# A change to a kernel

A Trainium2 kernel in raw Bass. Each change is traced through the code before it is run; then its result is given, and at the end why.

## The inputs

From the reference program:

~~~python
D_MODEL = 1024
BATCH = 1
SEQ = 512
DEPTH = 2
GRID_W = 64
CTX_LEN = 256
HEAD_DIM = 64
GQA_Q_HEADS = 8
GQA_KV_HEADS = 2
GQA_GROUP = GQA_Q_HEADS // GQA_KV_HEADS
DIFF_HEADS = 4
DIFF_V_DIM = 2 * HEAD_DIM
CONV_CH = 512
CONV_WIDTH = 31
D_FF = -(-8 * D_MODEL // (3 * 256)) * 256
Q_BLOCK = 128
ROPE_THETA = 10000.0
EPS = 1e-6
ATTN_SCALE = HEAD_DIM ** -0.5
GQA_Q_W = GQA_Q_HEADS * HEAD_DIM
GQA_KV_W = GQA_KV_HEADS * HEAD_DIM
DIFF_QK_W = DIFF_HEADS * 2 * HEAD_DIM
DIFF_V_W = DIFF_HEADS * DIFF_V_DIM
CONV_IN_W = 2 * CONV_CH
IN_WIDTHS = (GQA_Q_W, GQA_KV_W, GQA_KV_W, DIFF_QK_W, DIFF_QK_W, DIFF_V_W, CONV_IN_W)
D_IN = sum(IN_WIDTHS)
IN_OFFSETS = tuple(int(v) for v in np.cumsum(IN_WIDTHS)[:-1])
N_BRANCH = 3
kernel_name = "hybrid_gqa_diffattn_conformer_prefix_dit"
~~~

The reference program's inputs, by name, type and shape:

~~~text
x: float32 [1, 512, 1024]
c: float32 [1, 1024]
ctx: float32 [1, 256, 1024]
c_ctx: float32 [1024]
w_mod: float32 [2, 1024, 6144]
b_mod: float32 [2, 6144]
g_norm1: float32 [2, 1024]
w_in: float32 [2, 1024, 3328]
w_gate: float32 [2, 1024, 3072]
b_gate: float32 [2, 3072]
g_q_gqa: float32 [2, 64]
g_k_gqa: float32 [2, 64]
g_q_diff: float32 [2, 64]
g_k_diff: float32 [2, 64]
lambda_q1: float32 [2, 64]
lambda_k1: float32 [2, 64]
lambda_q2: float32 [2, 64]
lambda_k2: float32 [2, 64]
g_subln: float32 [2, 128]
w_dw: float32 [2, 31, 512]
b_dw: float32 [2, 512]
g_conv_ln: float32 [2, 512]
b_conv_ln: float32 [2, 512]
w_a: float32 [2, 512, 1024]
w_b: float32 [2, 512, 1024]
w_c: float32 [2, 512, 1024]
w_out: float32 [2, 1024, 1024]
g_norm2: float32 [2, 1024]
w_ffn_in: float32 [2, 1024, 5632]
w_ffn_out: float32 [2, 2816, 1024]
~~~

## The kernel

This version passes the check below. Parts that the changes do not touch are left out, as marked.

~~~python
from contextlib import ExitStack, contextmanager
import math
import numpy as np
import concourse.bass as bass
from concourse import mybir
F32 = mybir.dt.float32
F32R = mybir.dt.float32r
ALU = mybir.AluOpType
ACT = mybir.ActivationFunctionType
AX_X = mybir.AxisListType.X
P = 128
D = 1024
# ... lines 13 to 15 left out
TOK = LAT + CTX
HEAD = 64
# ... lines 18 to 46 left out
MOD_GROUP = 256
# ... lines 48 to 65 left out
        self.n, self.loops, self.banks = {}, [], banks
    def at(self, name, off=0):
        v = self.n.get(name, 0) + off
        for i, per in self.loops:
            if per.get(name):
                v = i * per[name] + v
        return v
    def pair(self, name, off=0):
        return self.banks[name][self.n.get(name, 0) + off]
    def step(self, name, k=1):
        self.n[name] = self.n.get(name, 0) + k
# ... lines 77 to 110 left out
        for g, (_, n) in enumerate(GROUPS):
# ... lines 112 to 119 left out
def build(nc, xT, vecs, consts, wdw, w_mod, w_in, w_gate, w_br, w_out, w_fi, w_fo, out):
    x_next = nc.dram_tensor("x_next", (P, KC, LAT), F32).ap()
    with ExitStack() as ctx:
# ... lines 123 to 125 left out
        def S(name):
            if name not in sems:
                sems[name] = ctx.enter_context(nc.semaphore("s_" + name))
            return sems[name]
# ... lines 130 to 132 left out
        RB = sb("RB", [P, 2 * KC * TOK], F32R)
        WHI = sb("WHI", [P, SLOTS, KC * P], F32R)
        WLO = sb("WLO", [P, SLOTS, KC * P], F32R)
        STG = sb("STG", [P, STAGES, KC * P], F32)
        X = sb("X", [P, KC, TOK], F32)
# ... lines 138 to 140 left out
        T = sb("T", [P, TOK], F32)
# ... lines 142 to 147 left out
        SCX = sb("SCX", [P, 4 * KC + P - 4], F32R)
# ... lines 149 to 154 left out
        RLN = sb("RLN", [P, 2], F32)
        v4 = lambda t, o, a, b: t[:, o:o + a * b].rearrange("p (a b) -> p a b", b=b)
        cat = lambda t, k, n=TOK: v4(t, k * n, 1, n)[:, 0, :]
        QB = RB[:, 0:4 * TOK].rearrange("p (b s t) -> p b s t", b=2, s=2)
# ... lines 159 to 164 stand in the diff
        PAIR = RB[:, :].rearrange("p (i s t) -> p i s t", i=KC, s=2)
        HOME = [0, 3, 5, 1, 2, 4, 6, 7]
        MOD1 = MOD[:, :, :, :, :].rearrange("p l a k s -> p (l a k s)")
        MM = M[:, 0:KC * TOK].rearrange("p (k t) -> p k t", k=KC)
# ... lines 169 to 174 stand in the diff
        first = [g for i in range(MOD_FIRST // 2) for g in (i, i + MOD_FIRST // 2)]
        LAMS = U[:, 0:VECS - V_LAM]
        SCX4 = SCX[:, 0:4 * KC].rearrange("p (k s) -> p k s", s=4)
        SC = v4(G, 0, KC, 2)
# ... lines 179 to 182 left out
        acc = [ps("acc0", 512), ps("acc1", 512)]
        aux = [ps("aux0", 512), ps("aux1", 512)]
# ... lines 185 to 203 left out
        late = lambda j: j < 3
        pt = lambda j, g: PTS[g % 2 if late(j) else 0]
        def attention_items(l):
            return [(j, i, q, k0) for j in range(HEADS) for i, (q, k0, _) in enumerate(qtiles(l))]
# ... lines 208 to 272 left out
        banks = {"acc": [], "aux": []}
        at = {}
# ... lines 275 to 278 left out
        def _(sp):
            c = Counts(banks)
            def tile(src, n):
                t = c.at("tile")
                s = t % STAGES
                for h, (a, w) in enumerate(halves(n)):
# ... lines 285 to 288 left out
                    sp.dma_start(STG[:, s, a:a + w], src[:, a:a + w]).then_inc(S(f"w_load{s}_{h}"), 16)
# ... lines 290 to 297 left out
            sp.dma_start(X[:, :, :], xT).then_inc(S("x"), 16)
# ... lines 299 to 301 left out
            for l in range(DEPTH):
                for t in [0, 2, 1, 3, *range(4, 10)]:
                    tile(w_in[l, t], KC * P)
                    if l and t == 3:
                        sp.wait_ge(S("x_done"), l)
                        sp.dma_start(x_next, X[:, :, 0:LAT]).then_inc(S("saved"), 16)
# ... lines 308 to 313 left out
                for kind, b, j in merge_order(l):
# ... lines 315 to 321 left out
                    if kind == "branch" and (b, j) == (2, KC - 1):
                        sp.wait_ge(S("madd"), madds(l, 2, AHEAD[l][-1]))
                        sp.wait_ge(S("c_split"), CC * (l + 1))
                        if l == 0:
                            sp.dma_start(X[:, :, :], xT).then_inc(S("x"), 16)
                        else:
                            sp.wait_ge(S("saved"), 16)
                            sp.dma_start(X[:, :, 0:LAT], x_next).then_inc(S("x"), 16)
# ... lines 330 to 344 left out
            for j in range(KC):
                sp.wait_ge(S("x_out"), j + 1)
                sp.dma_start(out[:, j, :], X[:, j, 0:LAT]).then_inc(S("stored"), 16)
            sp.wait_ge(S("stored"), 16 * KC)
        @block.gpsimd
        def _(pool):
# ... lines 351 to 387 left out
        def _(pe):
# ... lines 389 to 392 left out
            def open_acc():
                b = 1 - (in_use[-1] if in_use else banks["acc"][-1][0] if banks["acc"] else 1)
                in_use.append(b)
                n = opened["acc"][b]
                opened["acc"][b] = n + 1
                pe.wait_ge(S(f"acc_free{b}"), n + 1)
                return acc[b]
            def close_acc(mm, b):
                mm.then_inc(S("acc_full"), 1)
                in_use.remove(b)
                banks["acc"].append((b, opened["acc"][b] - 1))
                c.step("acc")
            def open_aux(more=0):
# ... lines 406 to 408 left out
                pe.wait_ge(S(f"aux_free{b}"), n + 1)
                return aux[b]
            def close_aux(mm):
                mm.then_inc(S("aux_full"), 1)
# ... lines 413 to 415 left out
            def wait_free(kind, *uses):
                for u in uses:
                    b, n = banks[kind][u]
                    pe.wait_ge(S(f"{kind}_free{b}"), n + 2)
# ... lines 420 to 425 left out
            def tile(kn, moving, rngs, ready=None, between=None, name=None, where=None, gate=False):
                s = c.at("tile") % SLOTS
                where = where or (len(rngs) - 1, kn // 2)
                for n, (a, w) in enumerate(rngs):
                    dst = open_aux() if gate else open_acc()
                    for k in range(kn):
# ... lines 432 to 437 left out
                        mm = product(dst[:, 0:w], WHI[:, s, k * P:(k + 1) * P], WLO[:, s, k * P:(k + 1) * P],
# ... lines 439 to 446 left out
            def tile_pair(rngs, others, ready, name, other, sem="h_ready"):
# ... lines 448 to 450 left out
                for k in range(KC):
# ... lines 452 to 455 left out
                    for i, (dst, (a, w)) in enumerate([*zip(dsts, rngs), *zip(odsts, others)]):
                        s = (t + (i >= len(rngs))) % SLOTS
                        mm = product(dst[:, 0:w], WHI[:, s, k * P:(k + 1) * P], WLO[:, s, k * P:(k + 1) * P],
# ... lines 459 to 491 left out
            def tile_chunks(name, rngs):
                s = c.at("tile") % SLOTS
                for n, (a, w) in enumerate(rngs):
                    dst = open_acc()
                    for k in range(KC):
                        if n == 0 and k in (0, KC // 2):
                            wait_half(k // (KC // 2))
                        mm = product(dst[:, 0:w], WHI[:, s, k * P:(k + 1) * P], WLO[:, s, k * P:(k + 1) * P],
# ... lines 500 to 507 left out
            def mod_half(q):
# ... lines 509 to 513 left out
                for k in range(4):
                    if k % 2 == 0:
                        wait_half(k // 2)
                    for w in (WHI, WLO):
                        mm = nc.tensor.matmul(sco[0][:, row:row + MOD_GROUP], SCX[:, 4 * (4 * q + k):4 * (4 * q + k) + P],
                                              w[:, s, k * MOD_GROUP:(k + 1) * MOD_GROUP],
                                              start=(q == k == 0 and w is WHI), stop=(q == 1 and k == 3 and w is WLO))
                mm.then_inc(S("mod_full"), 1)
# ... lines 522 to 547 left out
            def scores(l, g, j, q, k0):
# ... lines 549 to 552 left out
                for a, w, o in ([(0, LAT, 0), (LAT, CTX, LAT)] if k0 == 0 else [(LAT, CTX, 0)]):
                    for n, (x, y) in enumerate(((0, 0), (0, 1), (1, 0))):
                        for m in range(2):
                            h = slice(m * HEAD, m * HEAD + HEAD)
                            mm = nc.tensor.matmul(sco[m][:, o:o + w], QB[h, j % 2, x, q:q + P], KB[h, kv, y, a:a + w],
                                                  start=n == 0, stop=n == 2)
                            if n == 2 and (k0 or a):
                                mm.then_inc(S(f"scored{m}"), 1)
                c.step("sc")
            def turn_probs(name, slot, k0):
                c.step("pn")
                pe.wait_ge(S("pn"), c.at("pn"))
                ks = list(range(k0, 6))
                for i, part in enumerate([ks[0:3], ks[3:6]] if k0 == 0 else [ks]):
# ... lines 567 to 571 left out
            def weigh(name, j, g, k0, turned):
                kv = kv_buffer(j)
                wait_free("aux", *turned)
                dst = open_acc()
                for k in range(k0, 6):
                    mm = product(dst[:, 0:256], VB[:, kv, 0, k, :], VB[:, kv, 1, k, :],
# ... lines 578 to 583 stand in the diff
                close_aux(nc.tensor.matmul(open_aux()[:, 0:256], ONES, OSQ, start=True, stop=True))
            def attention(l):
                items = attention_items(l)
                n = n_tok(l)
                parts = lambda k0: 2 if k0 == 0 else 1
# ... lines 589 to 591 left out
                def slot(j, s):
                    for _ in range(FILL[l, kind_of(j + 1)][s]):
# ... lines 594 to 598 left out
                    if s == ends["q"] + 1:
                        head_sums(0, n, (l, j + 1, "qs"), uses("q"))
                    if j + 1 >= 4 and s == ends["k"] + 1:
                        head_sums(1, TOK, (l, j + 1, "ks"), uses("k"))
                    if j + 1 >= 4 and s == ends["v"] + 1:
                        turn_v((l, j + 1, "vt"), uses("v"))
                scores(l, 0, *items[0][0:1], *items[0][2:4])
                for g, (j, i, q, k0) in enumerate(items):
                    if i == 0:
                        chunks = project(j + 1)
                    after = items[g + 1] if g + 1 < len(items) else None
# ... lines 610 to 613 left out
                    if j < 4:
                        turn_probs((l, g, 1), 2 * (g % 2) + 1, k0)
                    if g and items[g - 1][0] >= 4 and items[g - 1][1] % 2:
                        sub_sums((l, g - 1, "ss"), at[l, g - 1, "o"])
                    if i == 0:
# ... lines 619 to 629 stand in the diff
                    slot(j, 2 * i + 1)
                sub_sums((l, g, "ss"), at[l, g, "o"])
                at["attention", l] = dict(c.n)
            def norm_sums(n, src):
                for a, w in halves(n):
                    dst = open_acc()
                    close_acc(nc.tensor.matmul(dst[:, 0:w], ONES, src[:, a:a + w], start=True, stop=True), acc.index(dst))
            def norm(l, k, n):
                c.step("nsq", KC)
                if (l, k) == (0, 0):
                    c.step("nadd", KC)
                    pe.wait_ge(S("nadd"), c.at("nadd"))
                    norm_sums(n, T)
# ... lines 643 to 646 left out
                for dst, (a, w, _) in zip(dsts, norm_parts(n)):
                    nc.tensor.matmul(dst[:, 0:w], ONES, MM[:, 0, a:a + w], start=True, stop=False)
                pe.wait_ge(S("nsq"), c.at("nsq"))
                for i, (dst, (a, w, _)) in enumerate(zip(dsts, norm_parts(n))):
                    at["sums", l, k, i] = c.at("aux")
                    close_aux(nc.tensor.matmul(dst[:, 0:w], ONES, MM[:, KC - 1, a:a + w], start=False, stop=True))
            def first_rows(n):
# ... lines 654 to 656 left out
                for k in range(KC):
                    mm = nc.tensor.matmul(sco[0][0:2, 512 * (n % 2):512 * (n % 2) + MOD_GROUP], SC[:, k, :],
                                          FIRST[:, 2 * n + k // 4, k % 4 * MOD_GROUP:(k % 4 + 1) * MOD_GROUP],
                                          start=k == 0, stop=k == KC - 1)
                mm.then_inc(S("f_full"), 1)
# ... lines 662 to 759 left out
        def _(act):
# ... lines 761 to 774 left out
            def hi():
# ... lines 776 to 782 left out
                for h, (a, w) in enumerate(halves(n)):
                    act.wait_ge(S(f"w_load{g}_{h}"), t // STAGES * 16 + 16)
                    nc.scalar.activation(WHI[:, s, a:a + w], STG[:, g, a:a + w], ACT.Copy).then_inc(S("w_hi"), 1)
                split.step("tile")
            def fn(dst, src, f, sem=None, **kw):
                ins = nc.scalar.activation(dst, src, f, **kw)
                if sem:
                    ins.then_inc(S(sem), 1)
                return ins
            def exp_set():
                nc.scalar.preload_act_table_set("natural_log_exp_and_others")
            def take(use):
                act.wait_ge(S("acc_full"), use + 2)
                return banks["acc"][use][0]
            def take_aux(use):
                act.wait_ge(S("aux_full"), use + 1)
                return banks["aux"][use][0]
            def evac_norm(l, p, use, a, w, g, kind="acc"):
                b = take(use) if kind == "acc" else take_aux(use)
# ... lines 802 to 805 left out
            def norm_factor(name, n, is_q):
# ... lines 807 to 809 left out
                for i, (a, w) in enumerate(halves(n)):
                    u = at[name, i]
                    b = take_aux(u)
                    fn(R[:, a:a + w], aux[b][:, 0:w], ACT.Ln, scale=1.0 if is_q else 1.0 / HEAD,
                       bias=EC[:, 1:2] if is_q else EC[:, 0:1], sem=f"aux_free{b}")
                    act.wait_ge(S(f"aux_free{b}"), banks["aux"][u][1] + 2)
                fn(R[:, 0:n], R[:, 0:n], ACT.Exp, scale=-0.5, sem="rs")
            def normed_hi(dst, p, n):
                c.step("y")
                act.wait_ge(S("y"), c.at("y"))
                fn(dst[:, 0, 0:n], XG[:, p, 0:n], ACT.Copy, sem="qhi")
# ... lines 821 to 826 stand in the diff
                    fn(VB[:, kv, 0, 3 * i:3 * i + 3, :], v4(aux[b], 0, 3, P), ACT.Copy, sem="vhi")
            def evac_conv_a(l, ch, use, a, w):
                act.wait_ge(S("u_zero"), l + 1)
                b = take(use)
                ps_ = conv_pieces(a, w)
                for k, (s, o, m) in enumerate(ps_):
                    fn(U[:, ch * UW + PAD + o:ch * UW + PAD + o + m], acc[b][:, s - a:s - a + m], ACT.Copy,
                       sem=f"acc_free{b}" if k == len(ps_) - 1 else "ua")
            def exp(m, g, k0):
                slot = 2 * (g % 2) + m
                n = TOK if k0 == 0 else CTX
# ... lines 838 to 849 stand in the diff
                    kk = slice(3 * i, 3 * i + 3) if k0 == 0 else slice(4, 6)
                    m = 3 if k0 == 0 else 2
                    fn(dst[0][:, kk, col:col + P], v4(aux[b], 0, m, P), ACT.Copy, sem="pth")
            def sub_factor(l, g):
                u = at[l, g, "ss"]
                b = take_aux(u)
                o = ORS[:, g // 2 % 2, :]
                fn(o, aux[b][:, 0:256], ACT.Ln, scale=1.0 / P, bias=EC[:, 0:1], sem=f"aux_free{b}")
                act.wait_ge(S(f"aux_free{b}"), banks["aux"][u][1] + 2)
                fn(o, o, ACT.Exp, scale=-0.5, sem="orr")
            def evac_gate(l, b, j, use, dst, a, w):
                o = V_BGATE + 24 * l + 8 * b + j
                acc_ = b == 0
                bank = take(use) if acc_ else take_aux(use)
                fn(dst, (acc if acc_ else aux)[bank][:, 0:w], ACT.Identity, bias=V[:, o:o + 1],
                   sem=f"{'acc' if acc_ else 'aux'}_free{bank}")
            def branch_hi(l, k):
                if k >= 4:
                    act.wait_ge(S("od"), 4 * nb(0) * (l > 0) + (k - 3) * nb(l))
                fn(PAIR[:, HOME[k], 0, 0:n_tok(l)], X[:, k, 0:n_tok(l)], ACT.Copy, sem="bhi")
# ... lines 870 to 874 left out
            def attention(l):
                items = attention_items(l)
                n = n_tok(l)
                def slot(j, s):
# ... lines 879 to 897 left out
                    for t, r, done in ends[s]:
# ... lines 899 to 912 left out
                        else:
                            evac_copy(XS[:, 1, a:a + w], u, w)
                            if done:
                                act.wait_ge(S(f"acc_free{banks['acc'][u][0]}"), banks["acc"][u][1] + 2)
# ... lines 917 to 920 left out
                    if s == last["q"] + 1:
                        norm_factor((l, j, "qs"), n, True)
                    if j >= 4 and s == last["k"] + 1:
                        norm_factor((l, j, "ks"), TOK, False)
                    if j >= 4 and s == last["v"] + 1:
                        values_hi((l, j, "vt"), kv_buffer(j))
                exp(0, 0, 0)
                exp(1, 0, 0)
                for g, (j, i, q, k0) in enumerate(items):
                    after = items[g + 1] if g + 1 < len(items) else None
                    turned_hi((l, g, 0), pt(j, g), 0 if j < 4 else P * (i % 2), k0)
                    if after:
                        exp(0, g + 1, after[3])
                        exp(1, g + 1, after[3])
                    slot(j + 1, 2 * i)
# ... lines 936 to 946 stand in the diff
                        fn(OSQ, acc[b][:, 0:256], ACT.Square, sem=f"acc_free{b}")
                    if g and items[g - 1][0] >= 4 and items[g - 1][1] % 2:
                        sub_factor(l, g - 1)
                    if j >= 4:
# ... lines 951 to 953 left out
                    if j == HEADS - 1:
# ... lines 955 to 959 left out
                        if g == len(items) - 1:
# ... lines 961 to 964 left out
            def mod_row():
# ... lines 966 to 969 left out
                fn(MROW[g % 2], sco[0][0:4, 512 * (g % 2):512 * (g % 2) + MOD_GROUP], ACT.Copy, sem="mod_row")
                c.step("mod")
                c.step("modt", 2)
            def square(l, j, n):
                wait_read(act, c, "acc", *range(1, nr(l) + 1))
                fn(MM[:, j, 0:n], X[:, j, 0:n], ACT.Square, sem="nsq")
            def square_out(l, j, n):
                for i in range(nr(l)):
                    kind = "aux" if j else "acc"
                    b, before = banks[kind][at[(l, "out", j), i]]
                    act.wait_ge(S(f"{kind}_free{b}"), before + 2)
                fn(MM[:, j, 0:n], X[:, j, 0:n], ACT.Square, sem="nsq")
            gated = []
            def gate(l, b, j):
                for r, (a, w) in enumerate(ranges(l, False)):
                    if gated:
                        u = at[(*gated[-1], "br"), r]
                        act.wait_ge(S(f"acc_free{banks['acc'][u][0]}"), banks["acc"][u][1] + 2)
# ... lines 988 to 990 left out
                    fn(G[:, a:a + w], aux[bank][:, 0:w], ACT.Sigmoid, bias=V[:, o:o + 1], sem=f"aux_free{bank}")
# ... lines 992 to 1004 left out
            def conv_root(l):
                w0 = conv_width(l)
                for i, (a, w) in enumerate(conv_halves(l)):
                    u = at["conv", l, 1, i]
                    b_ = take(u)
                    fn(U[:, UW + a:UW + a + w], acc[b_][:, 0:w], ACT.Ln, scale=1.0 / CONV_CH, bias=EC[:, 0:1], sem=f"acc_free{b_}")
                    act.wait_ge(S(f"acc_free{b_}"), banks["acc"][u][1] + 2)
                fn(U[:, UW:UW + w0], U[:, UW:UW + w0], ACT.Exp, scale=-0.5, sem="lrs")
            def conv_out(l, ch):
# ... lines 1014 to 1019 left out
                for s, o, m in conv_pieces(0, n_tok(l)):
                    fn(like(l, PAIR[:, HOME[ch], 0, s:s + m]), XC_piece(l, ch, o, m), ACT.Copy, sem="chi")
            def merged_hi(l, k):
                act.wait_ge(S("madd"), madds(l, 2, k))
                fn(H[:, 0, k, 0:n_tok(l)], MM[:, k, 0:n_tok(l)], ACT.Copy, sem="mhi")
            def root_parts(l, k, n):
                for i, (a, w, _) in enumerate(norm_parts(n)):
                    u = at["sums", l, k, i]
                    b = take_aux(u)
                    fn(R[:, a:a + w], aux[b][:, 0:w], ACT.Ln, scale=1.0 / D, bias=EC[:, 0:1], sem=f"aux_free{b}")
                    act.wait_ge(S(f"aux_free{b}"), banks["aux"][u][1] + 2)
                    fn(R[:, a:a + w], R[:, a:a + w], ACT.Exp, scale=-0.5, sem="nrs")
            def norm_root(n):
                for i, (a, w) in enumerate(halves(n)):
                    b = wait_acc()
                    fn(R[:, a:a + w], acc[b][:, 0:w], ACT.Ln, scale=1.0 / D, bias=EC[:, 0:1], sem=f"acc_free{b}")
                    act.wait_ge(S(f"acc_free{b}"), c.pair("acc", -1)[1] + 2)
# ... lines 1037 to 1043 left out
            def norm(l, k, n):
# ... lines 1045 to 1057 left out
                for j in range(1, KC):
# ... lines 1059 to 1065 left out
                    fn(H[:, 0, j, 0:n], MM[:, j, 0:n], ACT.Copy, sem="nhi")
# ... lines 1067 to 1079 left out
            fn(SCX4[:, :, 0:2], SC[:, :, :], ACT.Copy, sem="scx_hi")
# ... lines 1081 to 1084 left out
            def first_row(n):
# ... lines 1086 to 1088 left out
                fn(FROW[n % 2], sco[0][0:2, 512 * (n % 2):512 * (n % 2) + MOD_GROUP], ACT.Copy, sem="f_row")
# ... lines 1090 to 1092 left out
            for j in range(KC):
                fn(MM[:, j, :], X[:, j, :], ACT.Square, sem="nsq")
            first_row(2)
            first_row(3)
            for l in range(DEPTH):
# ... lines 1098 to 1107 left out
                norm_factor((l, 0, "ks"), TOK, False)
                normed_hi(KB[:, 0, :, :], 1, TOK)
                hi()
                act.wait_ge(S("qk"), qk_count(l, 0) - 1)
                for r, (a, w) in enumerate(wide):
                    evac_copy(XG[:, 1, a:a + w], at[(l, 0, "v"), r], w)
# ... lines 1114 to 1120 stand in the diff
                if l:
                    act.wait_ge(S("saved"), 16)
                attention(l)
                for b in range(2):
                    for j in range(KC):
# ... lines 1126 to 1135 left out
                        if b == 0 and j < EARLY:
                            for i in ([0, 1] if j == 0 else [j + 1] if j + 1 < EARLY else []):
                                bank, before = banks["acc"][at[(l, HEADS, f"m{i}"), nr(l) - 1]]
                                act.wait_ge(S(f"acc_free{bank}"), before + 2)
# ... lines 1140 to 1185 left out
                act.wait_ge(S(f"aux_free{bank}"), before + 2)
# ... lines 1187 to 1219 left out
                for g, (k0, m) in enumerate(GROUPS):
                    for f in range(m):
# ... lines 1222 to 1225 left out
                        for i, (a, w) in enumerate(slim):
                            bb, m_ = c.pair("acc", -1 if l else -2)
                            act.wait_ge(S(f"acc_free{bb}"), m_ + 2)
                            b_ = wait_acc()
                            fn(G[:, a:a + w], acc[b_][:, 0:w], ACT.Silu, sem=f"acc_free{b_}")
# ... lines 1231 to 1237 left out
                        for i, (a, w) in enumerate(slim):
                            if (g, f) == (0, 0):
                                bb, m_ = banks["aux"][at[(l, "up", 1), i]]
                                act.wait_ge(S(f"aux_free{bb}"), m_ + 2)
# ... lines 1242 to 1245 left out
                            fn(BR[:, 0, f, a:a + w], T[:, a:a + w], ACT.Copy, sem="midh")
# ... lines 1247 to 1259 left out
        def _(dve):
            c = Counts(banks)
# ... lines 1262 to 1270 left out
            def tt(dst, a, b, op):
                return nc.vector.tensor_tensor(dst, a, b, op)
            def rope(p, uses, kind="acc"):
                for u in uses:
                    b, n = banks[kind][u]
# ... lines 1276 to 1279 left out
                tt(G[:, 0:LAT], G[:, 0:LAT], SIN, ALU.mult).then_inc(S("rope"), 1)
                tt(XG[:, p, 0:LAT], XG[:, p, 0:LAT], COS, ALU.mult).then_inc(S("rope"), 1)
                c.step("rope", 2)
                dve.wait_ge(S("rope"), c.at("rope"))
                tt(XG[:, p, 0:LAT], XG[:, p, 0:LAT], G[:, 0:LAT], ALU.add).then_inc(S("rope2"), 1)
                c.step("rope2")
            def normed(p, n):
                dve.wait_ge(S("rope2"), c.at("rope2"))
                c.step("rs")
                dve.wait_ge(S("rs"), c.at("rs"))
                tt(XG[:, p, 0:n], XG[:, p, 0:n], R[:, 0:n], ALU.mult).then_inc(S("y"), 1)
                c.step("y")
            def normed_lo(dst, p, n):
# ... lines 1293 to 1298 stand in the diff
                    c.step("vhi")
                    dve.wait_ge(S("vhi"), c.at("vhi"))
                    tt(VB[:, kv, 1, 3 * i:3 * i + 3, :], v4(aux[b], 0, 3, P), VB[:, kv, 0, 3 * i:3 * i + 3, :].bitcast(F32),
                       ALU.subtract).then_inc(S(f"aux_free{b}"), 1)
            def maximum(m, g, k0):
# ... lines 1304 to 1308 left out
            def turned_lo(name, dst, col, k0):
                for i in range(2 if k0 == 0 else 1):
                    b, _ = banks["aux"][at[name, i]]
                    c.step("pth")
                    dve.wait_ge(S("pth"), c.at("pth"))
                    kk = slice(3 * i, 3 * i + 3) if k0 == 0 else slice(4, 6)
                    m = 3 if k0 == 0 else 2
                    tt(dst[1][:, kk, col:col + P], v4(aux[b], 0, m, P), dst[0][:, kk, col:col + P].bitcast(F32),
                       ALU.subtract).then_inc(S(f"aux_free{b}"), 1)
# ... lines 1318 to 1324 left out
            def diff_probs(l, g, k0):
# ... lines 1326 to 1335 left out
                nc.vector.scalar_tensor_tensor(PR[:, s, 0:n], PR[:, s + 1, 0:n], RLN[:, g % 2:g % 2 + 1], PR[:, s, 0:n],
                                               ALU.mult, ALU.add).then_inc(S("pn"), 1)
# ... lines 1338 to 1342 left out
            def gate_conv(l, ch):
                c.step("sig")
                dve.wait_ge(S("sig"), c.at("sig"))
                for s, o, m in conv_pieces(0, n_tok(l)):
                    u = U[:, ch * UW + PAD + o:ch * UW + PAD + o + m]
                    tt(u, u, XS[:, 1, s:s + m], ALU.mult).then_inc(S("glu"), 1)
            def branch_lo(l, k):
# ... lines 1350 to 1352 left out
                tt(PAIR[:, HOME[k], 1, 0:n], X[:, k, 0:n], PAIR[:, HOME[k], 0, 0:n].bitcast(F32), ALU.subtract).then_inc(S("bsplit"), 1)
# ... lines 1354 to 1362 left out
            def conv_taps(l, count):
                w0 = conv_width(l)
                for _ in range(count):
# ... lines 1366 to 1372 left out
                    nc.vector.scalar_tensor_tensor(o, like(l, U[:, ch * UW + t:ch * UW + t + w0]), WDW[:, l, ch, t:t + 1], o,
                                                   ALU.mult, ALU.add).then_inc(S("tap"), 1)
                    c.step("tap")
                    last_tap[l, ch] = c.at("tap")
            def attention(l):
                items = attention_items(l)
                n = n_tok(l)
                def slot(j, s):
# ... lines 1381 to 1396 left out
                    if j >= 4 and s == last["v"] + 1:
                        values_lo((l, j, "vt"), kv_buffer(j))
# ... lines 1399 to 1403 left out
                for g, (j, i, q, k0) in enumerate(items):
                    after = items[g + 1] if g + 1 < len(items) else None
                    if after:
                        maximum(0, g + 1, after[3])
                    turned_lo((l, g, 0), pt(j, g), 0 if j < 4 else P * (i % 2), k0)
# ... lines 1409 to 1412 left out
                    if j < 4 and not late(j):
                        turned_lo((l, g, 1), pt(j, g), P, k0)
# ... lines 1415 to 1417 left out
                        diff_probs(l, g + 1, after[3])
                    if late(j):
                        turned_lo((l, g, 1), pt(j, g), P, k0)
                    if j >= 4:
# ... lines 1422 to 1430 stand in the diff
                            branch_lo(l, i)
                        if g == len(items) - 1:
                            branch_lo(l, 3)
                            branch_lo(l, 4)
                sub_norm(l, g, j, q)
                c.n.update((k, at["attention", l][k]) for k in ("acc", "aux"))
            def mod_group(g):
# ... lines 1438 to 1442 left out
                tt(dst, src[:, :, 0:2], bias, ALU.add).then_inc(S("mod_part"), 1)
                dve.wait_ge(S("mod_part"), c.at("mod"))
                tt(dst, src[:, :, 2:4], dst, ALU.add).then_inc(S("mod_sum"), 1)
            def first_sum(n):
                g = first[n]
                dve.wait_ge(S("f_turned"), n + 1)
                tt(MOD1[:, g * 4:g * 4 + 4], sco[1][:, 512 * (n % 2):512 * (n % 2) + 4], V[:, V_BMOD + g * 4:V_BMOD + g * 4 + 4],
                   ALU.add).then_inc(S("f_sum"), 1)
            def first_gain(i):
                ks = slice(2 * i, 2 * i + 2)
                dve.wait_ge(S("f_sum"), 2 * i + 2)
                nc.vector.scalar_tensor_tensor(A[:, 0, 0, ks, :], MOD[:, 0, SC1, ks, :], 1.0, v4(V, V_G, KC, 2)[:, ks, :],
                                               ALU.add, ALU.mult).then_inc(S("f_gain"), 1)
            def gained(l, k, j, n):
                for a, w, s in norm_parts(n):
# ... lines 1458 to 1460 left out
                    nc.vector.scalar_tensor_tensor(MM[:, j, a:a + w], X[:, j, a:a + w], A[:, l, k, j, s:s + 1], R[:, a:a + w],
                                                   ALU.mult, ALU.mult).then_inc(S("ngm"), 1)
            def gained_lo(l, k, j, n):
                pieces = norm_parts(n)
                for i, (a, w, s) in enumerate(pieces):
# ... lines 1466 to 1468 left out
                    nc.vector.scalar_tensor_tensor(H[:, 1, j, a:a + w], MM[:, j, a:a + w], sh, H[:, 0, j, a:a + w].bitcast(F32),
                                                   ALU.add, ALU.subtract).then_inc(S("h_ready" if i == len(pieces) - 1 else "h_part"), 1)
            def norm(l, k, n):
                if (l, k) != (0, 0):
                    dve.wait_ge(S("mod_sum"), c.at("mod") + 1)
                    nc.vector.scalar_tensor_tensor(
                        A[:, l, k, :, :], MOD[:, l, SC1 if k == 0 else SC2, :, :], 1.0,
                        v4(V, V_G + (2 * l + k) * KC * 2, KC, 2), ALU.add, ALU.mult).then_inc(S("mod_gain"), 1)
# ... lines 1477 to 1483 left out
                def lo(j):
                    c.step("nhi")
                    dve.wait_ge(S("nhi"), c.at("nhi"))
                    tt(H[:, 1, j, 0:n], MM[:, j, 0:n], H[:, 0, j, 0:n].bitcast(F32), ALU.subtract).then_inc(S("h_ready"), 1)
# ... lines 1488 to 1500 left out
                for j in range(1, KC):
                    tt(MM[:, j, 0:n], X[:, j, 0:n], R[:, 0:n], ALU.mult).then_inc(S("ntm"), 1)
# ... lines 1503 to 1513 left out
            def residual(l, j, rngs, part, paired=False):
                for i, (a, w) in enumerate(rngs):
# ... lines 1516 to 1523 left out
                    for k, (s, m, st) in enumerate(ps_):
                        nc.vector.scalar_tensor_tensor(
                            X[:, j, s:s + m], src[:, s - a:s - a + m], MOD[:, l, part, j, st:st + 1],
                            X[:, j, s:s + m], ALU.mult, ALU.add).then_inc(S(f"{kind}_free{b}" if k == len(ps_) - 1 else "xpart"), 1)
            def all_evacuated():
                for back in (1, 2):
                    b, n = c.pair("acc", -back)
                    dve.wait_ge(S(f"acc_free{b}"), n + 2)
# ... lines 1532 to 1537 left out
            tt(SCX4[:, :, 2:4], SC[:, :, :], SCX4[:, :, 0:2].bitcast(F32), ALU.subtract).then_inc(S("scx"), 1)
            for l in range(DEPTH):
                for m in range(2):
                    o = (l * 4 + m * 2) * HEAD
                    tt(G[:, 512 + (2 * l + m) * HEAD:512 + (2 * l + m + 1) * HEAD], LAMS[:, o:o + HEAD], LAMS[:, o + HEAD:o + 2 * HEAD], ALU.mult).then_inc(S("lam_mul"), 1)
            dve.wait_ge(S("lam_mul"), 4)
            for i in range(4):
                nc.vector.tensor_reduce(LM[:, i:i + 1], G[:, 512 + i * HEAD:512 + (i + 1) * HEAD], AX_X, ALU.add).then_inc(S("lam"), 1)
            dve.wait_ge(S("lam_exp"), 1)
            for l in range(DEPTH):
                init = 0.8 - 0.6 * math.exp(-0.3 * l)
                tt(LM[:, 12 + l:13 + l], LM[:, 9 + 2 * l:10 + 2 * l], LM[:, 8 + 2 * l:9 + 2 * l], ALU.subtract).then_inc(S("lam_sub"), 1)
                dve.wait_ge(S("lam_sub"), l + 1)
                nc.vector.tensor_scalar(NEGLAM[:, l:l + 1], LM[:, 12 + l:13 + l], -init, None, ALU.add).then_inc(S("lam_neg"), 1)
# ... lines 1552 to 1554 left out
            for i in range(KC):
                c.step("nsq")
                dve.wait_ge(S("nsq"), c.at("nsq"))
                own("nadd", tt(T[:, :], T[:, :], MM[:, i, :], ALU.add))
# ... lines 1559 to 1562 left out
            for l in range(DEPTH):
# ... lines 1564 to 1568 left out
                    dve.wait_ge(S("wdw"), 16)
                    dve.wait_ge(S("wdw_zero"), 1)
                rope(1, [at[(l, 0, "k"), r] for r in range(len(wide))])
                normed(1, TOK)
                normed_lo(KB[:, 0, :, :], 1, TOK)
# ... lines 1574 to 1580 stand in the diff
                        u = at[(l, b, j, "br"), r]
                        bank, before = banks["acc"][u]
                        gate = G[:, a:a + w]
                        if b == 0 and j < EARLY:
                            gate = MM[:, 4 + j, a:a + w]
# ... lines 1586 to 1589 left out
                        else:
                            gb, gn = banks["aux"][at[(l, b, j, "gate"), r]]
                            dve.wait_ge(S(f"aux_free{gb}"), gn + 2)
                        dve.wait_ge(S("acc_full"), u + 2)
                        if b == 0:
                            tt(MM[:, j, a:a + w], gate, acc[bank][:, 0:w], ALU.mult).then_inc(S(f"acc_free{bank}"), 1)
                        else:
                            dve.wait_ge(S("madd"), c.at("madd") + 1)
                            tt(T[:, a:a + w], gate, acc[bank][:, 0:w], ALU.mult).then_inc(S(f"acc_free{bank}"), 1)
                            dve.wait_ge(S(f"acc_free{bank}"), before + 2)
                            tt(MM[:, j, a:a + w], MM[:, j, a:a + w], T[:, a:a + w], ALU.add).then_inc(S("madd"), 1)
# ... lines 1601 to 1604 left out
                def merged_lo(k):
                    c.step("mhi")
                    dve.wait_ge(S("mhi"), c.at("mhi"))
                    tt(H[:, 1, k, 0:n], MM[:, k, 0:n], H[:, 0, k, 0:n].bitcast(F32), ALU.subtract).then_inc(S("msplit"), 1)
                w0 = conv_width(l)
                for b in range(2):
                    for j in range(KC):
                        conv_taps(l, MERGE_TAPS[l][KC * b + j])
                        mod_groups(at["turned", l, b, j])
# ... lines 1614 to 1619 left out
                tt(sum_, XC(l, 0), XC(l, 1), ALU.add).then_inc(S("lad"), 1)
                c.step("lad")
                for ch in (2, 3):
                    dve.wait_ge(S("lad"), c.at("lad"))
                    tt(sum_, sum_, XC(l, ch), ALU.add).then_inc(S("lad" if ch == 2 else "lsum"), 1)
                    if ch == 2:
                        c.step("lad")
                mod_groups(at["turned", l, "mean"])
                means = [banks["acc"][at["conv", l, 0, i]] for i in range(2)]
                for ch in range(CC):
                    for i, (a, w) in enumerate(conv_halves(l)):
# ... lines 1631 to 1635 left out
                        ins.then_inc(S(f"acc_free{b_}" if ch == CC - 1 else "lc0" if i == 0 else "lcen"), 1)
                for b_, before in means:
                    dve.wait_ge(S(f"acc_free{b_}"), before + 2)
# ... lines 1639 to 1646 left out
                mod_groups(at["turned", l, "root"])
                dve.wait_ge(S("lrs"), l + 1)
                for ch in range(CC):
                    tt(XC(l, ch), XC(l, ch), like(l, U[:, UW:UW + w0]), ALU.mult).then_inc(S("lnx"), 1)
                for ch in range(CC):
                    for s, o, m in conv_pieces(0, n):
# ... lines 1653 to 1655 left out
                        tt(like(l, PAIR[:, HOME[ch], 1, s:s + m]), XC_piece(l, ch, o, m),
                           like(l, PAIR[:, HOME[ch], 0, s:s + m]).bitcast(F32), ALU.subtract).then_inc(S("c_split" if last else "clo"), 1)
# ... lines 1658 to 1661 left out
                    mod_groups(at["turned", l, 2, j])
# ... lines 1663 to 1677 left out
                for g, (k0, m) in enumerate(GROUPS):
                    for f in range(m):
                        mod_groups(at["turned", l, "up", g, f])
                        c.step("acc", nr(l))
                        for i, (a, w) in enumerate(slim):
                            name = "mid_chunks" if i == len(slim) - 1 else "mid_half"
                            if (g, f) == (0, 0):
                                b_, before = banks["acc"][at[(l, "up", 0), i]]
                                dve.wait_ge(S(f"acc_free{b_}"), before + 2)
# ... lines 1687 to 1690 left out
                                tt(T[:, a:a + w], G[:, a:a + w], aux[b_][:, 0:w], ALU.mult).then_inc(S(f"aux_free{b_}"), 1)
                            else:
# ... lines 1693 to 1695 left out
                                tt(T[:, a:a + w], G[:, a:a + w], acc[b_][:, 0:w], ALU.mult).then_inc(S(f"acc_free{b_}"), 1)
# ... lines 1697 to 1702 left out
                        mod_groups(at["turned", l, "down", g, j])
# ... lines 1704 to 1772 left out
~~~

## The check

Each version is built for the chip and then run in the instruction-level simulator with its race detector on. The run must end, and the outputs must be finite and agree with the reference within bounds. A version can fail by a data race, a semaphore race, a deadlock, NaN or inf, wrong values, a read of memory that it has not written, or a refusal by the build. The simulator fills memory that was never written with NaN and refuses most reads of bytes that still belong to an earlier tile.

## Change 1, to the kernel above

~~~diff
--- before.py
+++ after.py
@@ -159,6 +159,7 @@
         KB = RB[:, 4 * TOK:8 * TOK].rearrange("p (b s t) -> p b s t", b=2, s=2)
         VB = RB[:, 8 * TOK:12 * TOK].rearrange("p (b s k d) -> p b s k d", b=2, s=2, k=6)
         PT = RB[:, 12 * TOK:16 * TOK].rearrange("p (s k q) -> p s k q", s=2, k=6)
+        VG = RB[:, 8 * TOK:10 * TOK].rearrange("p (k m s d) -> p k m s d", k=6, m=2, s=2)
         PTS = [[PT[:, s] for s in range(2)],
                [v4(RB, o * TOK, 6, 256) for o in (6, 10)]]
         BR = RB[:, :].rearrange("p (s k t) -> p s k t", s=2, k=KC)
@@ -169,6 +170,7 @@
         PR = M[:, 0:4 * TOK].rearrange("p (n t) -> p n t", n=4)
         XG = M[:, 4 * TOK:6 * TOK].rearrange("p (n t) -> p n t", n=2)
         XS = M[:, 6 * TOK:8 * TOK].rearrange("p (n t) -> p n t", n=2)
+        OTH = T[:, 512:768].rearrange("p (n q) -> p n q", n=2)
         OSQ, ORS = T[:, 512:768], T[:, 0:512].rearrange("p (n q) -> p n q", n=2)
         MROW = [R[0:4, 64 + MOD_GROUP * i:64 + MOD_GROUP * (i + 1)] for i in range(2)]
         FROW = [G[0:2, 16 + 256 * i:16 + 256 * (i + 1)] for i in range(2)]
@@ -578,6 +580,20 @@
                                  pt(j, g)[0][:, k, :], pt(j, g)[1][:, k, :], k == k0, k == 5)
                 at[name] = c.at("acc")
                 close_acc(mm, acc.index(dst))
+            def weigh_grouped(name, j, g, k0, turned):
+                wait_free("aux", *turned)
+                dst = open_acc()
+                for m in range(2):
+                    qs = slice(m * P, m * P + P)
+                    for k in range(k0, 6):
+                        both = VG[:, k, m, :, :].rearrange("p s d -> p (s d)")
+                        if k < 5:
+                            nc.tensor.matmul(dst[:, qs], both, pt(j, g)[0][:, k, qs], start=k == k0, stop=False)
+                        nc.tensor.matmul(dst[0:HEAD, qs], VG[:, k, m, 0, :], pt(j, g)[1][:, k, qs], start=False, stop=False)
+                        if k == 5:
+                            mm = nc.tensor.matmul(dst[:, qs], both, pt(j, g)[0][:, k, qs], start=False, stop=True)
+                at[name] = c.at("acc")
+                close_acc(mm, acc.index(dst))
             def sub_sums(name, use):
                 wait_free("acc", use)
                 at[name] = c.at("aux")
@@ -619,11 +635,11 @@
                         wait_free("aux", *(at[(l, 0 if j < 4 else j, "vt"), a] for a in range(2)))
                     if g and late(items[g - 1][0]):
                         k1 = items[g - 1][3]
-                        weigh((l, g - 1, "o"), items[g - 1][0], g - 1, k1,
+                        weigh_grouped((l, g - 1, "o"), items[g - 1][0], g - 1, k1,
                               [at[(l, g - 1, m), p] for m in range(2) for p in range(parts(k1))])
                     if j < 4 and not late(j):
                         slot(j, 2 * i + 1)
-                        weigh((l, g, "o"), j, g, k0, [at[(l, g, m), p] for m in range(2) for p in range(parts(k0))])
+                        weigh_grouped((l, g, "o"), j, g, k0, [at[(l, g, m), p] for m in range(2) for p in range(parts(k0))])
                         continue
                     if j >= 4 and i % 2:
                         weigh((l, g, "o"), j, g, k0, [at[(l, e, 0), p] for e in (g - 1, g) for p in range(parts(k0))])
@@ -821,6 +837,11 @@
             def evac_copy(dst, use, w, sem=None):
                 b = take(use)
                 fn(dst, acc[b][:, 0:w], ACT.Copy, sem=f"acc_free{b}")
+            def grouped_values_hi(name):
+                for i in range(2):
+                    b = take_aux(at[name, i])
+                    fn(VG[:, 3 * i:3 * i + 3, :, 0, :], aux[b][:, 0:3 * P].rearrange("p (k m d) -> p k m d", k=3, m=2),
+                       ACT.Copy, sem="vhi")
             def values_hi(name, kv):
                 for i in range(2):
                     b = take_aux(at[name, i])
@@ -838,12 +859,11 @@
                 act.wait_ge(S(f"max{m}"), c.at(f"sc{m}") + 1)
                 fn(PR[:, slot, 0:n], sco[m][:, 0:n], ACT.Exp, bias=NM[:, slot:slot + 1], accum_out=L[:, slot:slot + 1], sem="exp" if m else "exp0")
                 c.step(f"sc{m}")
-            def grouped_out(l, g, j, q):
+            def grouped_out(l, g):
                 b = take(at[l, g, "o"])
                 for m in range(2):
-                    rows = slice(m * HEAD, m * HEAD + HEAD)
-                    fn(X[rows, j, q:q + P], acc[b][rows, m * P:(m + 1) * P], ACT.Copy,
-                       sem=f"acc_free{b}" if m else "oraw")
+                    fn(OTH[m * HEAD:m * HEAD + HEAD, g % 2, :], acc[b][HEAD - m * HEAD:2 * HEAD - m * HEAD, m * P:(m + 1) * P],
+                       ACT.Copy, sem="oth")
             def turned_hi(name, dst, col, k0):
                 for i in range(2 if k0 == 0 else 1):
                     b = take_aux(at[name, i])
@@ -936,11 +956,11 @@
                     if j < 4:
                         turned_hi((l, g, 1), pt(j, g), P, k0)
                     if g and late(items[g - 1][0]):
-                        grouped_out(l, g - 1, items[g - 1][0], items[g - 1][2])
+                        grouped_out(l, g - 1)
                     if j < 4:
                         slot(j + 1, 2 * i + 1)
                         if not late(j):
-                            grouped_out(l, g, j, q)
+                            grouped_out(l, g)
                     elif i % 2:
                         b = take(at[l, g, "o"])
                         fn(X[:, j, q - P:q + P], acc[b][:, 0:256], ACT.Copy, sem="oraw")
@@ -1114,7 +1134,7 @@
                 norm_factor((l, 0, "qs"), n, True)
                 normed_hi(QB[:, 0, :, :], 0, n)
                 hi()
-                values_hi((l, 0, "vt"), 0)
+                grouped_values_hi((l, 0, "vt"))
                 for r, (a, w) in enumerate(slim):
                     evac_conv_a(l, 0, at[(l, 0, "a"), r], a, w)
                 hi()
@@ -1293,6 +1313,22 @@
                 c.step("qhi")
                 dve.wait_ge(S("qhi"), c.at("qhi"))
                 tt(dst[:, 1, 0:n], XG[:, p, 0:n], dst[:, 0, 0:n].bitcast(F32), ALU.subtract).then_inc(S("qk"), 1)
+            def grouped_values_lo(name):
+                for i in range(2):
+                    b, _ = banks["aux"][at[name, i]]
+                    c.step("vhi")
+                    dve.wait_ge(S("vhi"), c.at("vhi"))
+                    ks = slice(3 * i, 3 * i + 3)
+                    tt(VG[:, ks, :, 1, :], aux[b][:, 0:3 * P].rearrange("p (k m d) -> p k m d", k=3, m=2),
+                       VG[:, ks, :, 0, :].bitcast(F32), ALU.subtract).then_inc(S(f"aux_free{b}"), 1)
+            def grouped_add(l, g, j, q):
+                b, _ = banks["acc"][at[l, g, "o"]]
+                c.step("oth", 2)
+                dve.wait_ge(S("oth"), c.at("oth"))
+                for m in range(2):
+                    rows = slice(m * HEAD, m * HEAD + HEAD)
+                    tt(X[rows, j, q:q + P], acc[b][rows, m * P:(m + 1) * P], OTH[rows, g % 2, :],
+                       ALU.add).then_inc(S(f"acc_free{b}" if m else "oadd"), 1)
             def values_lo(name, kv):
                 for i in range(2):
                     b, _ = banks["aux"][at[name, i]]
@@ -1422,9 +1458,13 @@
                         slot(j + 1, 2 * i)
                     if g and items[g - 1][0] >= 4 and items[g - 1][1] % 2:
                         sub_norm(l, g - 1, items[g - 1][0], items[g - 1][2])
+                    if g and late(items[g - 1][0]):
+                        grouped_add(l, g - 1, items[g - 1][0], items[g - 1][2])
                     front, behind = HEAD_TAPS[l][j][i] if j in HEAD_TAPS[l] else (0, 0)
                     conv_taps(l, front)
                     slot(j + 1, 2 * i + 1)
+                    if j < 4 and not late(j):
+                        grouped_add(l, g, j, q)
                     conv_taps(l, behind)
                     if j == HEADS - 1:
                         if i < 3:
@@ -1574,7 +1614,7 @@
                 rope(0, [at[(l, 0, "q"), r] for r in range(len(slim))], "aux" if paired(l, 0) else "acc")
                 normed(0, n)
                 normed_lo(QB[:, 0, :, :], 0, n)
-                values_lo((l, 0, "vt"), 0)
+                grouped_values_lo((l, 0, "vt"))
                 attention(l)
                 def merge(b, j):
                     for r, (a, w) in enumerate(slim):
~~~

### Trace

1. The hunks, in the diff's order.
- `VG`: a view of `RB[:, 8*TOK:10*TOK]`, indexed k, m, s, d.
- `OTH`: a view of `T[:, 512:768]`, two slots of 128 columns, on the same bytes as `OSQ`.
- `weigh_grouped` (PE): one acc bank, stationary from `VG`, moving from `pt`.
- Both grouped `weigh` calls go to `weigh_grouped`.
- `grouped_values_hi` (ACT): aux into `VG` s=0, semaphore `vhi`.
- `grouped_out`: ACT writes `OTH` instead of `X`; `oth` gets 2; it no longer increments `oraw` or `acc_free`.
- Its two call sites lose j and q.
- `values_hi` for head 0 is replaced.
- `grouped_values_lo` and `grouped_add` (DVE): `VG` s=1 with `aux_free`; `X` from acc plus `OTH`, with `oadd` and `acc_free`.
- `grouped_add` is called for g-1 before `conv_taps(l, front)`, and for g after the slot when j is 3.
- `values_lo` for head 0 is replaced.

2. Sizes. `TOK` is 512+256 = 768. `VG` spans 1536 elements = 6·2·2·64, so d = 64. `VB` has 3072 elements, so `VG` is exactly `VB[:, 0]`. `PTS[1]` covers 6..8 and 10..12 TOK, and `PT` covers 12..16. None touches 8..10. `OTH` is 256 = 2·128. No allocation grows.

3. Does `VG` get the right values? `aux[b][:, 0:3*P]` is 384 = 3·2·64, token block k, then kv head m, then d. ACT writes s=0 for k 0..2, then 3..5. DVE subtracts the written hi and writes s=1. `vhi` rises by one per i and DVE steps by one per i; `aux_free{b}` gets one per bank use, as `values_lo` gave. Operands have three free dimensions at most, all 4-byte, with one PSUM input. The `vt` `wait_free` at i == 0 precedes any `weigh_grouped`: g=0 weighs nothing while `late`, and at g=1 PE is already past the wait. Closed.

4. The matmul shapes. `both` is [128, 128], contiguous over (s d). With `pt[0][:, k, qs]`, rows 0..63 get Vhi·Phi and rows 64..127 get Vlo·Phi. The second matmul adds Vhi·Plo to rows 0..63. These are the three terms of the old product for kv head m and query block m. An output of 64 partitions from 0 covers quadrants 0 and 1. The Trainium skill's PSUM page, describing the zero region, mentions float32r matmuls forcing the column group while clearing still follows the quadrants written; this gives no objection to M = 64.

5. Flags, k0=0, m=0: k=0 `both` start, then lo; k=1..4 the same without start; k=5 lo, then `both` with stop. For k0=4: k=4 starts, k=5 stops. `start=k == k0` is always in the `k < 5` arm, so every group starts. `mm` is set at k=5. Does m=1's start spoil m=0? It clears bits over the whole 2 KiB bank, not data, and nothing accumulates into columns 0..127 afterwards. Within m=1, the full-row start sets the bits for rows 0..63 before the 64-row matmul adds. Closed.

6. The combination. For m=0, `OTH[0:64]` takes acc rows 64..127, columns 0..127 (lo term); `grouped_add` adds acc rows 0..63. For m=1, `OTH[64:128]` takes acc rows 0..63, columns 128..255 (hi terms), and acc rows 64..127 are added. Both sums land in `X[rows, j, q:q+P]`, the old destination. `grouped_add` has one SBUF input and one PSUM input, at start partitions 0 or 64 alike.

7. Bank conflict between ACT and DVE on acc? DVE waits `oth` at 2, 4, 6, and so on, meaning both ACT copies of this item are done. ACT had waited `acc_full`, so PE's writes are ordered too. ACT's next touch of that bank needs PE to reopen it, which needs `acc_free{b}` from DVE's m=1 add. There is exactly one `acc_free` increment per bank use, as before, so the `before + 2` waits elsewhere keep their values.

8. Is reuse of an `OTH` slot ordered? ACT writes slot g%2 at item g; DVE read it for g-2. Between weigh g-2 and weigh g stands weigh g-1, and `open_acc` takes the bank other than the one in use or, with none in use, other than the one last closed, so g-2's bank was reopened by weigh g at the latest. PE had waited for DVE's add. Closed by `pe.wait_ge(S(f"acc_free{b}"), n + 1)`.

9. `OTH` against `OSQ`: the first Square comes at j=4, i=1. DVE's last add (j=3) precedes `maximum(0, g+1)` of the next item in its queue, and ACT waits on `max{m}` in `exp` before that Square. VectorE is strict FIFO per the Trainium skill's PSUM page. The old T users in the print (`nadd`, `merge`, the FFN's `midh`) lie before the norms and projections whose results feed attention. Other T uses inside left-out slot code cannot be seen.

10. `X` changes writer. Save to `x_next`: ACT waits `saved` before `attention(l)`, and DVE's first add waits `oth` from ACT after that. Earlier ACT reads of X precede the same `oth`. Later readers: `branch_hi(l, k)` for k<4 has no wait of its own and relied on ACT's own write. It runs at j = 7; by then ACT has taken acc uses that PE opened after DVE's `acc_free`. The m=0 add increments only `oadd`, but it precedes the m=1 add on the same FIFO engine, the form `residual` has with `xpart`. `branch_lo` depends on ACT's hi copy, itself after those adds.

11. `oraw` loses one increment per grouped item. No printed line waits on `oraw`. `sub_norm`'s body is left out, so a count there that included the grouped items would stall. Its visible inputs run through `sub_factor`'s `orr`, which follows the Square issued after the j>=4 `oraw` copy. The printed lines show no such stall.

12. Cycle test. PE at a late item g: turn(g,1), weigh(g-1), slot 2i+1. ACT: `turned_hi(g,1)`, `grouped_out(g-1)`, slot 2i+1. DVE: `turned_lo(g,1)`, `grouped_add(g-1)`, slot 2i+1. All three agree. At j=3 every engine runs the slot first, then the item's own weigh, out and add. At j=3, i=0, g-1 is served first and then g, two pairs of `oth`, matching ACT's order. At j=4, i=0, g-1 is j=3, not `late`, so nothing is served twice. Before its add DVE needs scores, exps, turns and what its slots wait for from the projections, and neither PE nor ACT places these behind the released bank in the printed order; the place of `scores(g+1)` is left out.

13. Weighing. No certain fault is found. The riskiest access is DVE's read of acc after ACT's, closed by `dve.wait_ge(S("oth"), c.at("oth"))`, with the bank released by the m=1 `acc_free`. Residual risk sits in left-out waits on `oraw` and left-out uses of T. The forecast is a pass.

Verdict before the run: it passes the check (chance of passing: 77 in 100).

### Result

The version passed the check. It also gave the right result on a Trainium2 chip.

## Why change 1 passed

A near version failed with a data race:

~~~text
PsumBankConflict: PSUM bank conflict (core 0): DVE READ(acc1) and the earlier Activation READ(acc1) both use PSUM bank 1, partitions 0-31, and nothing orders them: the earlier instruction is Activation instruction #93 and engine DVE is only synchronized with Activation instructions through #92.
Prior Instruction I-19809 : ACT Activation out=[dt.float32@T_set+49664:[[768, 64], [1, 128]]] in=[dt.float32@acc1_set+128:[[512, 64], [1, 128]], 0, 1, 0] func=ActivationFunctionType.Copy  update:S[s_oth]++1
[cut]
~~~

From that version to this one:

~~~diff
--- before.py
+++ after.py
@@ -1324,8 +1324,8 @@
             def grouped_add(l, g, j, q):
                 b, _ = banks["acc"][at[l, g, "o"]]
+                c.step("oth", 2)
+                dve.wait_ge(S("oth"), c.at("oth"))
                 for m in range(2):
                     rows = slice(m * HEAD, m * HEAD + HEAD)
-                    c.step("oth")
-                    dve.wait_ge(S("oth"), c.at("oth"))
                     tt(X[rows, j, q:q + P], acc[b][rows, m * P:(m + 1) * P], OTH[rows, g % 2, :],
                        ALU.add).then_inc(S(f"acc_free{b}" if m else "oadd"), 1)
~~~

The easiest place to break is the acc bank that two engines now read. ACT's `grouped_out` copies for m=0 from acc partitions 64..127 and for m=1 from partitions 0..63. DVE's `grouped_add` for m=0 reads partitions 0..63 of the same bank. DVE's first read and ACT's second therefore share quadrants, although their columns differ (0..127 against 128..255). The pair stays apart because `c.step("oth", 2)` and `dve.wait_ge(S("oth"), c.at("oth"))` stand before the m loop, so both ACT copies are finished before either add.

The near version stepped `oth` by one inside the loop. Its m=0 add needed only the first copy. The message names an Activation read of `acc1_set+128` over 64 partitions, which is the m=1 copy, against a DVE read in partitions 0-31. DVE was synchronized only through Activation #92, while that copy was #93. That the DVE read is the m=0 add is likely; the shown part of the message does not print that instruction.

The rule, from the message and from the PSUM page, goes by bank and quadrant: two reads collide even at disjoint columns. The m=1 add alone raises `acc_free`, after both ACT copies, so PE cannot reopen the bank early.

The trace in hindsight. Step 7 decided it: DVE waits for `oth` at 2, 4, 6, so both ACT copies precede both adds, and the bank is freed once, by the m=1 add. Step 6 gives the crossed partition ranges that make this wait necessary, though the trace did not spell out that a wait for one copy would fail. 

Steps 9, 11 and 12 rested partly on left-out code: other uses of `T`, the body of `sub_norm` and the place of `scores`. The pass settles for the simulator that no `oraw` count stalls, no such use of `T` races and no cycle closes. The chip run separately gave the right result.

To carry over. When a change lets a second engine read a PSUM bank that another engine reads in several instructions, check by bank and quadrant that each of its reads is ordered, one way or the other, against every one of those reads that shares a quadrant with it, not only against the one whose data it needs.
